# A change to a kernel

A Trainium2 kernel in raw Bass. Each change is traced through the code before it is run; then its result is given, and at the end why.

## The inputs

From the reference program:

~~~python
D_MODEL = 1024
BATCH = 1
SEQ = 256
DEPTH = 2
MEM_LEN = 256
ROPE_THETA = 500000.0
ROPE_FRAC = 4
LN_EPS = 1e-5
NEG_INF = -1e30
DEEPNORM_ALPHA = (2 * DEPTH) ** 0.25
DEEPNORM_BETA = (8 * DEPTH) ** -0.25
A_HEADS = 4
A_QK_DIM = D_MODEL // 32
A_V_DIM = 2 * A_QK_DIM
A_QBLK = 128
B_HEADS = 6
B_HEAD_DIM = D_MODEL // 16
B_GROUPS = ((128, 1), (512, 4), (2048, 16))
C_HEADS = 4
C_K_DIM = 3 * D_MODEL // 64
C_V_DIM = 3 * D_MODEL // 32
C_GATE_RANK = 16
C_GATE_TAU = 16.0
C_CHUNK = 16
IN_SPLITS = (
    A_HEADS * 2 * A_QK_DIM, A_HEADS * 2 * A_QK_DIM, A_HEADS * A_V_DIM,
    B_HEADS * B_HEAD_DIM, B_HEADS * B_HEAD_DIM, B_HEADS * B_HEAD_DIM,
    C_HEADS * C_K_DIM, C_HEADS * C_K_DIM, C_HEADS * C_V_DIM, C_HEADS * C_V_DIM,
    C_GATE_RANK,
)
IN_BOUNDS = tuple(int(c) for c in np.cumsum((0,) + IN_SPLITS))
IN_COLS = IN_BOUNDS[-1]
VALUE_SLOTS = (2, 5, 8)
XA_HEADS = 4
XA_HEAD_DIM = D_MODEL // XA_HEADS
N_EXPERTS = 8
TOP_K = 2
F_MOE = 7 * D_MODEL // 2
~~~

The reference program's inputs, by name, type and shape:

~~~text
x: float32 [1, 256, 1024]
mem: float32 [1, 256, 1024]
positions: int32 [1, 256]
w_in: float32 [2, 1024, 3088]
lam_q1: float32 [2, 32]
lam_k1: float32 [2, 32]
lam_q2: float32 [2, 32]
lam_k2: float32 [2, 32]
diff_norm_g: float32 [2, 64]
gla_wa2: float32 [2, 16, 192]
gla_ba: float32 [2, 192]
gla_norm_g: float32 [2, 96]
w_out: float32 [2, 1024, 1024]
ln_mix_g: float32 [2, 1024]
ln_mix_b: float32 [2, 1024]
xa_wq: float32 [2, 1024, 1024]
xa_wkv: float32 [2, 1024, 2048]
xa_wo: float32 [2, 1024, 1024]
ln_xa_g: float32 [2, 1024]
ln_xa_b: float32 [2, 1024]
ffd_w13: float32 [1, 1024, 5632]
ffd_w2: float32 [1, 2816, 1024]
moe_router: float32 [1, 1024, 8]
moe_w13: float32 [1, 8, 1024, 7168]
moe_w2: float32 [1, 8, 3584, 1024]
ln_ffn_g: float32 [2, 1024]
ln_ffn_b: float32 [2, 1024]
~~~

## The kernel

This version passes the check below. Parts that the changes do not touch are left out, as marked.

~~~python
import math
from contextlib import ExitStack
import numpy as np
import concourse.bass as bass
from concourse import mybir
F32 = mybir.dt.float32
I32 = mybir.dt.int32
F32R = mybir.dt.float32r
ALU = mybir.AluOpType
ACT = mybir.ActivationFunctionType
AX = mybir.AxisListType.X
P = 128
D = 1024
S = 256
T = S // P
KC = D // P
N = 512
# ... lines 18 to 31 left out
F_DENSE = 2816
NE, F_MOE = 8, 3584
EXTRA = 3
ROPE = 8
RAW_SLOTS = 7
DENSE_SLOTS = 5
SPLIT_SLOTS = 3
RAW_ORDER = (6, 4, 0, 1, 2, 5, 3)
HALF = KC * N // 2
IN_P, KV_P, OUT_P, Q_P, O_P = 6, 4, 2, 2, 2
MIX_PANELS = IN_P + KV_P + OUT_P + Q_P + O_P
FFN_CHUNKS = -(-F_DENSE // N)
W2_P = -(-(F_DENSE // P) // 4)
L1 = MIX_PANELS + 2 * FFN_CHUNKS + W2_P
# ... lines 46 to 69 stand in the diff
            homes[l, n, g] = (("h_qk", "dec_early", "tr", "dec_late"),
                              ("ring", "o_tok", "qk", "dec_early"),
                              ("dec_late", "h_gate", "ring", "qk"))[stage][at]
    return homes
HIGH_HOME = high_homes()
HIGH_BEFORE = {name: max((m for m in SPLIT_HALVES[:i] if HIGH_HOME[m] == HIGH_HOME[name]), default=None)
               for i, name in enumerate(SPLIT_HALVES)}
# ... lines 77 to 88 left out
def shape_constants():
    i = np.arange(P)
    q = np.arange(S).reshape(T, P).T
    k = np.arange(S)
# ... lines 93 to 99 left out
    for v in range(LEVELS):
        half = (P // 2) >> v
        block = i // (2 * half)
        lower = (i // half) % 2 == 0
        level[:, v, :] = (block[:, None] == block[~lower][None, :]) & lower[:, None]
# ... lines 105 to 113 left out
def bass_decoder(nc, a, out):
    ctx = ExitStack()
    with ctx:
        def sb(name, shape, dt=F32):
            return ctx.enter_context(nc.sbuf_tensor(name, shape, dt))
        def sem(name):
            return ctx.enter_context(nc.semaphore(name))
        with ExitStack() as scope:
            ring_r = scope.enter_context(nc.sbuf_tensor("ring_r", [P, RAW_SLOTS, HALF], F32R))
        ring = sb("ring", [P, RAW_SLOTS, HALF])
# ... lines 124 to 127 left out
        ident, before, ones, place = (square[:, n, :] for n in range(4))
# ... lines 129 to 154 left out
        with ExitStack() as scope:
            def sbe(name, shape, dt=F32):
                return scope.enter_context(nc.sbuf_tensor(name, shape, dt))
# ... lines 158 to 161 left out
            xe_hi = sbe("xe_hi", [P, KC, P], F32R)
            xe_lo = sbe("xe_lo", [P, KC, P], F32R)
# ... lines 164 to 171 left out
            backT = sbe("backT", [P, T * P], F32R)
        with ExitStack() as scope:
            def twin(name, shape):
# ... lines 175 to 181 stand in the diff
        late = sb("late", [P, 4 * KC * N])[:, :]
        xT = sb("xT", [P, KC, S])
        tr = late[:, 0:4096].rearrange("p (b s) -> p b s", b=16)
        kT = late[:, 4096:6144].rearrange("p (c s) -> p c s", c=KC)
        v_mem = late[:, 6144:8192].rearrange("p (t d) -> p t d", t=T)
        o_tok = late[:, 8192:10240].rearrange("p (t d) -> p t d", t=T)
# ... lines 188 to 190 left out
        x_hi = xT_r[:, :, :]
        x_lo = late_r[:, 0:2048].rearrange("p (c s) -> p c s", c=KC)
        xa_lo = [late_r[:, c0:c0 + D].rearrange("p (c s) -> p c s", c=KC) for c0 in (11264, 4096)]
        gla_sq = late[:, 14336:15360].rearrange("p (t n) -> p t n", t=T)[:, :, 0:CH * CV]
        pT_cross = dec[:, 0:2, :].rearrange("p v (c s) -> p (v c) s", c=4)
# ... lines 196 to 201 stand in the diff
        h_hi = h_r[:, :, :].rearrange("p t n -> p (t n)")[:, 0:F_DENSE // P * S].rearrange("p (c s) -> p c s", s=S)
        h_lo = late_r[:, 2048:2048 + F_DENSE // P * S].rearrange("p (c s) -> p c s", s=S)
        q_tok = h[:, :, 0:D]
        o_xa = h[:, :, D:2 * D]
        cpad = sb("cpad", [P, T, 3 * CH, 64])
        qk = sb("qk", [P, 2, 2, 2 * S])
        spare = ring[:, RAW_SLOTS - 1, :]
        st = spare[:, 0:8 * P].rearrange("p (b h s) -> p b h s", b=4, h=2)
# ... lines 210 to 216 stand in the diff
        mask_a = sb("mask_a", [P, T, S])
        mask_b = sb("mask_b", [P, T, S])
        level = sb("level", [P, LEVELS, P // 2], I32)
        lamv = sb("lamv", [P, DEPTH, 4, AQ])
        g_a = sb("g_a", [P, DEPTH, AV])
# ... lines 222 to 224 left out
        w_rank = sb("w_rank", [P, DEPTH, KC, CR])
# ... lines 226 to 231 left out
        wr_split = sb("wr_split", [P, 2, KC, CR], F32R)
        wr_hi, wr_lo = (wr_split[:, m, :, :] for m in range(2))
# ... lines 234 to 240 stand in the diff
        sums = sb("sums", [P, 4 * UNITS])
        rsum = sb("rsum", [P, 4 * UNITS])
        ps = ctx.enter_context(nc.psum_tensor("ps", [P, 8, N], F32))
# ... lines 244 to 249 left out
        dense_in = [sem(f"dense_in{s}") for s in range(DENSE_SLOTS)]
        dense_used = sem("dense_used")
        dense_hi, dense_lo = sem("dense_hi"), sem("dense_lo")
# ... lines 253 to 256 left out
        tp_taken = [sem(f"tp_taken{b}") for b in range(4)]
# ... lines 258 to 266 left out
        rope_done = sem("rope_done")
# ... lines 268 to 313 left out
        pstep = sem("pstep")
# ... lines 315 to 317 left out
        TURN = {"x0": 0, "mem": 1}
# ... lines 319 to 344 left out
        def raw_half(l, n, g):
            return dense_view(ring[:, HALF_AT[l, n, g] % DENSE_SLOTS, :], l, n, g)
# ... lines 347 to 351 left out
        def high_chunk(l, n, g, c):
            view = high_half(l, n, g)
            return view[:, c // 2, c % 2, :] if HIGH_HOME[l, n, g] in high_split else view[:, c, :]
        def low_half(l, n, g):
            return dense_view(ring_r[:, HALF_AT[l, n, g] % DENSE_SLOTS, :], l, n, g)
        def half_view(buffer, q, slots):
            return buffer[:, q % slots, :].rearrange("p (c n) -> p c n", c=4 if q < 4 * MOE_PAIRS else 2)
        def piece_bank(i):
            return (1, 1, 5, 7, 5, 2, 3, 1)[i]
# ... lines 361 to 372 left out
        def wait_used(engine, index):
# ... lines 374 to 379 left out
            elif IN_P <= n < IN_P + KV_P:
                engine.wait_ge(kv_psum, 2 * KV_P * l + 2 * (n - IN_P) + 2)
# ... lines 382 to 388 left out
        block = ctx.enter_context(nc.Block())
        @block.sync
        def _(sp):
# ... lines 392 to 397 left out
            sp.dma_start(raw_half(*SPLIT_HALVES[0])[:, 2:4, :], dense_src(*SPLIT_HALVES[0])[:, 2:4, :])\
                .then_inc(dense_in[0], 16)
# ... lines 400 to 425 left out
            def dense(l, n):
                for g in range(1 if n == L1 - 1 else 2):
                    at = HALF_AT[l, n, g]
                    if at == 0:
                        continue
                    if at >= DENSE_SLOTS:
                        wait_used(sp, at - DENSE_SLOTS)
                    sp.dma_start(raw_half(l, n, g), dense_src(l, n, g)).then_inc(dense_in[at % DENSE_SLOTS], 16)
# ... lines 434 to 436 left out
            for l in range(DEPTH):
                for n in range(L1 if l == 0 else MIX_PANELS):
                    dense(l, n)
                    if l == 0 and n == 1:
                        sp.dma_start(mem_tok, a["mem"][0].rearrange("(t p) d -> p t d", p=P)).then_inc(mem_in, 16)
# ... lines 442 to 469 left out
            for q, slot in enumerate(RAW_ORDER):
                if slot < DENSE_SLOTS:
                    wait_used(sp, max(i for i in range(len(DENSE_HALVES)) if i % DENSE_SLOTS == slot))
                elif slot == DENSE_SLOTS:
                    wait_used(sp, max(HALF_AT[name] for name in SPLIT_HALVES if HIGH_HOME[name] == "ring"))
# ... lines 475 to 486 left out
            for m, (t, at) in enumerate(((0, slice(0, D)), (1, slice(0, N)), (1, slice(N, D)))):
                sp.wait_ge(ln_done, T * 5 + m + 1)
                sp.dma_start(out[0].rearrange("(t p) d -> p t d", p=P)[:, t, at], acc[:, t, at]).then_inc(out_done, 16)
            sp.wait_ge(out_done, 16 * 3)
        @block.gpsimd
        def _(pool):
# ... lines 493 to 496 left out
            def clear(parity):
                pool.memset(qk[:, parity, :, :], 0.0).then_inc(zeros_ready, 1)
# ... lines 499 to 516 left out
        @block.scalar
        def _(act):
# ... lines 519 to 523 left out
            def take(l, n, t, dst, signal):
# ... lines 525 to 527 left out
                act.copy(dst, ps[:, b, :]).then_inc(signal, 1)
# ... lines 529 to 532 left out
            def turn(m, dst, tiles=range(T)):
                for t in tiles:
                    b = 2 * t
                    act.wait_ge(tp_ready[b], m + 1)
# ... lines 537 to 547 stand in the diff
                    k = dense_splits[0]
                    name = SPLIT_HALVES[k]
                    at = HALF_AT[name]
                    act.wait_ge(dense_in[at % DENSE_SLOTS], 16 * (at // DENSE_SLOTS + 1))
                    if HIGH_BEFORE[name]:
                        wait_used(act, HALF_AT[HIGH_BEFORE[name]])
                    act.copy(high_half(*name), as_high(raw_half(*name), *name)).then_inc(dense_hi, 1)
                    dense_splits[0] += 1
            def take_piece(l, i):
                act.wait_ge(kv_psum, 2 * KV_P * l + i + 1)
                act.copy(piece_out(i), ps[:, piece_bank(i), :]).then_inc(kv_act, 1)
            for n, (dst, src) in enumerate((
# ... lines 560 to 563 left out
            def first_high():
                act.wait_ge(first_in, 16)
                act.copy(high_half(*SPLIT_HALVES[0])[:, 0:2, :], raw_half(*SPLIT_HALVES[0])[:, 0:2, :]).then_inc(first_hi, 1)
            def rest_high():
                act.wait_ge(dense_in[0], 16)
                act.copy(high_half(*SPLIT_HALVES[0])[:, 2:4, :], raw_half(*SPLIT_HALVES[0])[:, 2:4, :]).then_inc(dense_hi, 1)
                dense_splits[0] += 1
            turn_split(TURN["x0"], (0,), (0,))
            first_high()
            turn_split(TURN["x0"], (0,), (1,))
            rest_high()
            def high(q, i, first=False):
                act.wait_ge(raw_in[q % RAW_SLOTS], 96 * i + 16 * (q // RAW_SLOTS + 1))
                if not first:
                    act.wait_ge(half_used, ITEM_HALVES * i + (q + 1))
                act.copy(w_hi[:, q % SPLIT_SLOTS, :], ring[:, RAW_ORDER[q % RAW_SLOTS], :]).then_inc(hi_ready, 1)
            turn_split(TURN["x0"], (1,))
            split_high(3)
            act.wait_ge(angles, 1)
            act.activation(trig[:, :, :, :], angr[:, :, :, :], ACT.Sin).then_inc(trig_ready, 1)
            for l in range(DEPTH):
                for n in range(IN_P):
                    take(l, n, 0, h[:, 0, n * N:(n + 1) * N], h_act)
# ... lines 587 to 600 stand in the diff
                        act.wait_ge(lam_dots, l + 1)
                        act.activation(lams[:, 0:2], lams[:, 0:2], ACT.Exp).then_inc(lam_exps, 1)
                    if n == 3:
# ... lines 604 to 610 stand in the diff
                        if l == 0:
                            act.wait_ge(pstep, 2)
                        else:
# ... lines 614 to 616 left out
                        act.copy(cpad[:, :, CH:2 * CH, 0:CK],
                                 h[:, :, C_K:C_VAL].rearrange("p t (h k) -> p t h k", h=CH)).then_inc(cqk_ready, 1)
                for r in (0, 2):
                    act.wait_ge(tr_psum[r], 2 * l + 1)
                    act.copy(tr[:, 2 * r:2 * r + 2, :], ps[:, 4 + r, :].rearrange("p (b s) -> p b s", b=2))\
                        .then_inc(tr_sb[r], 1)
                for r in (4, 6):
                    act.wait_ge(tr_psum[r % 4], 2 * l + 2)
                    act.copy(tr[:, 2 * r:2 * r + 2, :], ps[:, 4 + r % 4, :].rearrange("p (b s) -> p b s", b=2))\
                        .then_inc(tr_sb[r % 4], 1)
                def exps(u):
                    act.wait_ge(max_ready, UNITS * l + u + 1)
                    for i in range(4):
                        w = P * ((u if u < 4 else i) % 2 + 1)
                        ins = act.activation(s4[:, u % 2, i, 0:w], s4[:, u % 2, i, 0:w], ACT.Exp,
# ... lines 632 to 637 stand in the diff
                    act.wait_ge(turn_ready, UNITS * l + u + 1)
                    c0, c1 = (0, 2) if u < 4 and u % 2 == 0 else (2, 6) if u < 4 else (0, 6)
                    if c0 == 0:
                        ins = act.copy(pT[:, 0:2, :], ps[:, 2, 0:2 * P].rearrange("p (c s) -> p c s", c=2))
                        if c1 > 2:
                            done(ins)
                    if c1 == 6:
                        ins = act.copy(pT[:, 2:6, :], ps[:, 3, :].rearrange("p (c s) -> p c s", c=4))
                    ins.then_inc(turn_taken, 1)
                    if u in (0, 4, 6):
                        take_piece(l, (0, None, None, None, 2, None, 4)[u])
                    if u == 4:
                        act.wait_ge(dec_diff, l + 1)
# ... lines 651 to 659 stand in the diff
                act.wait_ge(level_scores, GSTEPS * (l + 1))
                for hp in range(2):
                    act.copy(stx[:, :, hp, :], ps[:, 4 + 2 * hp, 0:S].rearrange("p (b s) -> p b s", b=2))\
# ... lines 663 to 667 left out
                split_high(1)
                turn_split(TURN["mix", l])
                take_piece(l, 7)
                split_high(2)
                turn_split(TURN["x1", l], (0,))
                split_high(3)
# ... lines 674 to 679 left out
                def cross_turned(t):
                    act.wait_ge(xturn_ready, T * l + t + 1)
                    act.copy(pT_cross, ps[:, 4 + 2 * t:6 + 2 * t, :].rearrange("p b (c s) -> p (b c) s", c=4))\
                        .then_inc(xturn_taken, 1)
                def take_q(n):
                    take(l, IN_P + KV_P + OUT_P + n, 0, q_tok[:, 0, n * N:(n + 1) * N], q_act)
                take_q(0)
                turn_split(TURN["x1", l], (1,))
                take_q(1)
                turn(TURN["q", l], xT, (0,))
                split_high(2)
                cross_exps(0)
                split_high(1)
                cross_turned(0)
                turn(TURN["q", l], xT, (1,))
                split_high(1)
# ... lines 696 to 703 left out
                else:
                    def turn_second(g):
                        act.wait_ge(tp_ready[2 + g], TURN["x2", l] + 1)
                        act.copy(xT[:, 4 * g:4 * g + 4, P:2 * P],
                                 ps[:, 2 * g, :].rearrange("p (c s) -> p c s", c=4)).then_inc(tp_taken[2 + g], 1)
# ... lines 709 to 745 left out
            def misc(j, i, dst, groups, signal):
# ... lines 747 to 749 left out
                act.copy(dst, ps[:, 6 + b, 0:groups * P].rearrange("p (c s) -> p c s", c=groups)).then_inc(signal, 1)
# ... lines 751 to 755 left out
            def take_y(i):
                for n in range(2):
# ... lines 758 to 761 left out
                    act.copy(y_hi[:, n * N:(n + 1) * N], ps[:, 4 + n, :]).then_inc(y_high, 1)
# ... lines 763 to 785 left out
            last = act.value_load(table_i[0:1, 4:5], min_val=NE - 1, max_val=NE + EXTRA - 1)
# ... lines 787 to 797 left out
        def _(dve):
# ... lines 799 to 812 left out
            def turn(m, dst, tiles=range(T)):
                for t in tiles:
                    b = 2 * t + 1
                    dve.wait_ge(tp_ready[b], m + 1)
                    dve.tensor_copy(dst[:, 4:8, t * P:(t + 1) * P],
                                    ps[:, 4 + b, :].rearrange("p (c s) -> p c s", c=4)).then_inc(tp_taken[b], 1)
# ... lines 819 to 821 left out
            def layer_norm(k, xx, t, of_squares=None, parts=1):
# ... lines 823 to 830 left out
                done(dve.scalar_tensor_tensor(xx, xx, mv[:, t, 0:1], ln_gb[:, 0, :], ALU.subtract, ALU.mult))
                l, s = divmod(k, 3)
                dve.wait_ge(rstd_ready, POWERS * l + 4 + T * s + t)
                for m in range(parts):
                    at = slice(m * D // parts, (m + 1) * D // parts)
                    done(dve.scalar_tensor_tensor(xx[:, at], xx[:, at], rstd[:, t:t + 1], ln_gb[:, 1, at], ALU.mult, ALU.add))
                    dve.sem_inc(ln_done, 1)
            def residual(l, n0, n, t):
# ... lines 839 to 841 left out
                xs = x[:, t, n * N:(n + 1) * N]
                done(dve.scalar_tensor_tensor(xs, xs, ALPHA, ps[:, b, :], ALU.mult, ALU.add))
# ... lines 844 to 858 stand in the diff
                    name = SPLIT_HALVES[k]
                    dve.wait_ge(dense_hi, k + 1)
                    dve.tensor_tensor(as_high(low_half(*name), *name), as_high(raw_half(*name), *name),
                                      high_half(*name).bitcast(F32), ALU.subtract).then_inc(dense_lo, 1)
                    dense_splits[0] += 1
            def take_piece(l, i):
                dve.wait_ge(kv_psum, 2 * KV_P * l + i + 1)
                dve.tensor_copy(piece_out(i), ps[:, piece_bank(i), :]).then_inc(kv_dve, 1)
            def low(q, i):
                dve.wait_ge(hi_ready, ITEM_HALVES * i + (q + 1))
                dve.tensor_tensor(w_lo[:, q % SPLIT_SLOTS, :], ring[:, RAW_ORDER[q % RAW_SLOTS], :],
                                  w_hi[:, q % SPLIT_SLOTS, :].bitcast(F32), ALU.subtract).then_inc(lo_ready, 1)
            def first_low(chunks):
                return dve.tensor_tensor(low_half(*SPLIT_HALVES[0])[:, chunks, :], raw_half(*SPLIT_HALVES[0])[:, chunks, :],
                                         high_half(*SPLIT_HALVES[0])[:, chunks, :].bitcast(F32), ALU.subtract)
            turn_split(TURN["x0"], (0,))
# ... lines 875 to 877 left out
            first_low(slice(2, 4)).then_inc(dense_lo, 1)
            dense_splits[0] += 1
            turn_split(TURN["x0"], (1,))
            split_low(3)
# ... lines 882 to 886 left out
            done(dve.tensor_scalar(ang[:, 1, :, :], ang[:, 1, :, :], MAGIC, None, ALU.subtract))
# ... lines 888 to 895 left out
            def rope(base, heads, width, pairs, stride):
# ... lines 897 to 905 left out
                for t in range(T):
                    dve.tensor_tensor(x1[:, t], w[0][:, t], w[1][:, t], ALU.subtract)
                    ins = dve.tensor_tensor(x2[:, t], w[2][:, t], w[3][:, t], ALU.add)
                done(ins)
            def level_exponents(v):
                half = (P // 2) >> v
                sums_v = decay_sum[:, :, :, :].rearrange("p a t s -> p (a t s)").rearrange("p (n w) -> p n w", w=2 * half)
                dve.tensor_tensor(dec[:, v, :].rearrange("p (n w) -> p n w", w=2 * half), sums_v,
                                  sums_v[:, :, half - 1:half].to_broadcast([P, 2 * S // (2 * half), 2 * half]),
                                  ALU.subtract)
            for l in range(DEPTH):
                lam_init = 0.8 - 0.6 * math.exp(-0.3 * l)
                for n in range(IN_P):
                    if l == 1 and n == 0:
                        layer_norm(2, x, 1)
# ... lines 921 to 933 stand in the diff
                        done(dve.tensor_tensor(lamp[:, :, :], lv[:, :, 0, :], lv[:, :, 1, :], ALU.mult))
                        done(dve.tensor_reduce(lams[:, 0:2], lamp[:, :, :], AX, ALU.add))
                        dve.sem_inc(lam_dots, 1)
                        done(dve.tensor_scalar(g_a[:, l, :], g_a[:, l, :], 1.0 - lam_init, None, ALU.mult))
                    if n == 2:
                        dve.wait_ge(h_act, IN_P * l + 3)
# ... lines 940 to 942 left out
                        dve.sem_inc(rope_done, 1)
                    if n == 3:
# ... lines 945 to 952 left out
                        done(dve.tensor_tensor(lams[:, 2:3], lams[:, 1:2], lams[:, 0:1], ALU.subtract))
# ... lines 954 to 957 left out
                            dve.wait_ge(pstep, 2)
                        zh = zz.rearrange("p a (t h k) -> p a t h k", t=T, h=CH)
# ... lines 960 to 965 stand in the diff
                            for t in range(T):
                                ins = dve.tensor_tensor_scan(decay_sum[:, pair, t, :], ones, tr[:, 14 + pair, t * P:(t + 1) * P],
# ... lines 968 to 972 left out
                        dve.tensor_tensor(d7[:, :, 0, :], decay_sum[:, :, 0, :],
                                          decay_sum[:, :, 0, P - 1:P].to_broadcast([P, 2, P]), ALU.subtract)
                        done(dve.tensor_copy(d7[:, :, 1, :], decay_sum[:, :, 1, :]))
# ... lines 976 to 1021 left out
                oa = o_tok[:, :, 0:S].rearrange("p t (h k) -> p t h k", h=AH)
                for u in range(UNITS):
                    if u + 1 < UNITS:
# ... lines 1025 to 1032 stand in the diff
                        dve.wait_ge(pv_done, UNITS * l + 4)
                        done(dve.tensor_copy(o_tok[:, :, 0:S], ps[:, 0, :].rearrange("p (t n) -> p t n", t=T)))
                        dve.sem_inc(oa_taken, 1)
                    if u == 5:
                        done(dve.tensor_tensor(oa_sq, o_tok[:, :, 0:S], o_tok[:, :, 0:S], ALU.mult))
                        done(dve.tensor_reduce(var[:, :].rearrange("p (t h) -> p t h", t=T),
                                               oa_sq.rearrange("p t (h k) -> p t h k", h=AH), AX, ALU.add))
# ... lines 1040 to 1047 left out
                def dilated_output():
                    done(dve.reciprocal(rsum[:, 16:28], sums[:, 16:28]))
                    for t in range(T):
                        rv = rsum[:, 16 + t:28:2].unsqueeze(2).to_broadcast([P, BH, BD])
                        done(dve.tensor_tensor(o_tok[:, t, S:S + BH * BD].rearrange("p (h k) -> p h k", h=BH),
# ... lines 1053 to 1055 left out
                def products(s):
                    half = P if s > LEVELS else P >> s
                    qs, ks = (qk_all[:, 2 * S * n:2 * S * (n + 1)].rearrange("p (m w) -> p m w", w=2 * half) for n in range(2))
# ... lines 1059 to 1064 left out
                    if s <= LEVELS:
                        into = qk[:, s % 2, 0, :].rearrange("p (b h n i) -> p b h n i", b=4, h=2, i=half)
                        for hp in range(2):
                            r = slice(64 * hp, 64 * hp + 64)
                            q4, d4 = (v[r, :, upper].rearrange("p (b n) i -> p b n i", b=4) for v in (qs, ds))
                            dve.tensor_tensor(into[r, :, hp], q4, d4, ALU.mult)
                    else:
                        dve.tensor_tensor(qk[:, s % 2, 0, 0:S].rearrange("p (m i) -> p m i", i=half), qs[:, :, upper],
                                          ds[:, :, upper], ALU.mult)
                    dve.tensor_tensor(qk[:, s % 2, 1, :].rearrange("p (m w) -> p m w", w=2 * half)[:, :, lower],
                                      ks[:, :, lower], ds[:, :, lower], ALU.mult).then_inc(level_ready, 1)
                def combine(s):
# ... lines 1077 to 1081 left out
                    else:
                        half = P >> s
                        n = P // (2 * half)
                        into = st.rearrange("p b h (n w) -> p (b h) n w", n=n)[:, :, :, half:]
                        mask = level[:, s - 1, :].rearrange("p (n i) -> p n i", n=n).unsqueeze(1).to_broadcast([P, 8, n, half])
                        ins = dve.copy_predicated(into, mask,
                                                  ps[:, level_bank(s), :].rearrange("p (m n i) -> p m n i", m=8, n=n))
# ... lines 1089 to 1099 stand in the diff
                split_low(1)
                for t in range(T):
# ... lines 1102 to 1104 left out
                for t in range(T):
                    dve.wait_ge(rstd_ready, POWERS * l + t + 2)
                    oc = o_tok[:, t, S + BH * BD:D].rearrange("p (h k) -> p h k", h=CH)
                    done(dve.tensor_tensor(oc, ps[:, 2 + t, 0:CH * CV].rearrange("p (h k) -> p h k", h=CH),
                                           rstd[:, 4 * t:4 * t + 4].unsqueeze(2).to_broadcast([P, CH, CV]), ALU.mult))
                    oc = o_tok[:, t, S + BH * BD:D]
# ... lines 1111 to 1113 left out
                turn_split(TURN["mix", l], (0,))
                split_low(1)
                turn_split(TURN["mix", l], (1,))
                split_low(2)
                out_p = IN_P + KV_P
                residual(l, out_p, 0, 0)
                split_low(1)
# ... lines 1121 to 1123 left out
                turn_split(TURN["x1", l], (0,))
                split_low(1)
                residual(l, out_p, 1, 1)
                split_low(1)
                layer_norm(3 * l, x, 1)
                split_low(1)
                turn_split(TURN["x1", l], (1,))
                def take_q(n):
                    take(l, IN_P + KV_P + OUT_P + n, 1, q_tok[:, 1, n * N:(n + 1) * N], q_dve)
# ... lines 1133 to 1177 left out
                else:
# ... lines 1179 to 1188 left out
                    def scale(t, g):
                        at = slice(g * N, (g + 1) * N)
# ... lines 1191 to 1233 left out
                if l == 0:
                    for n in range(FFN_CHUNKS + 1):
# ... lines 1236 to 1253 left out
                        if n >= 1:
                            m = n - 1
                            c = min(4, F_DENSE // P - 4 * m)
                            for t in range(T):
                                at = (slice(None), slice(4 * m, 4 * m + c), slice(t * P, (t + 1) * P))
                                dve.wait_ge(h_split, 2 * m + t + 1)
                                dve.tensor_tensor(h_lo[at],
                                                  ps[:, 4 + 2 * (m % 2) + t, 0:c * P].rearrange("p (c s) -> p c s", c=c),
                                                  h_hi[at].bitcast(F32), ALU.subtract).then_inc(hT_sb[t], 1)
# ... lines 1263 to 1294 left out
            def misc_low(j, i, hi, lo, split, count):
                b = j % 2
                dve.wait_ge(split, count)
                dve.tensor_tensor(lo, ps[:, 6 + b, :].rearrange("p (c s) -> p c s", c=4), hi.bitcast(F32),
                                  ALU.subtract).then_inc(misc_taken[b], 1)
# ... lines 1300 to 1343 left out
            def take_y(i, halves=range(2)):
                for n in halves:
                    dve.wait_ge(y_high, 2 * i + (n + 1))
                    dve.tensor_tensor(y_lo[:, n * N:(n + 1) * N], ps[:, 4 + n, :], y_hi[:, n * N:(n + 1) * N].bitcast(F32),
                                      ALU.subtract).then_inc(y_split, 1)
# ... lines 1349 to 1390 left out
            item(0, first=True)
            n_items = dve.value_load(table_i[0:1, 0:1], min_val=NE, max_val=NE + EXTRA)
            last = dve.value_load(table_i[0:1, 4:5], min_val=NE - 1, max_val=NE + EXTRA - 1)
            with dve.Fori(1, n_items) as i:
                item(i)
            take_y(last)
            for t in range(T):
                for n in range(2):
                    add_up(last, 2 * t + n, last_banks=True)
            for n in range(2):
                dve.wait_ge(added[n], 2 * last + 2)
# ... lines 1402 to 1407 left out
        @block.tensor
        def _(pe):
            def turn_tile(m, src, t):
                for g in range(2):
                    b = 2 * t + g
                    if m:
                        pe.wait_ge(tp_taken[b], m)
# ... lines 1415 to 1417 left out
                    ins.then_inc(tp_ready[b], 1)
            def turned(m, t):
# ... lines 1420 to 1428 stand in the diff
                elif m == 0:
                    pe.wait_ge(dense_hi, SPLIT_AT[l, n, g] + 1)
                if m == 2:
                    pe.wait_ge(dense_lo, SPLIT_AT[l, n, g] + 1)
            STEPS = 24
            def gemm(l, n, tiles=range(T), steps=range(STEPS)):
                u = acc_use(l, n)
                _, _, w = w_panel(l, n).shape
                for t in tiles:
# ... lines 1438 to 1440 left out
                    for step in steps:
# ... lines 1442 to 1444 left out
                        p, q = HI_LO[m]
                        k = 4 * g + c
                        if p == 1 and MIX_PANELS - O_P <= n < MIX_PANELS:
                            lhs = xa_lo[t][:, k, :]
                        else:
                            lhs = (x_hi, x_lo)[p][:, k, t * P:(t + 1) * P]
                        weights = low_half(l, n, g)[:, c, :] if q else high_chunk(l, n, g, c)
                        ins = pe.matmul(ps[:, b, 0:w], lhs, weights, start=(step == 0), stop=(step == STEPS - 1))
# ... lines 1453 to 1459 left out
            def piece(l, i, chunks=range(KC)):
# ... lines 1461 to 1470 left out
                for step in chunks:
                    if n < 2:
                        block, c0 = divmod(step, 4)
                        parts = (2 * c0, 2 * c0 + 1)
                    else:
                        parts = (step,)
# ... lines 1477 to 1491 stand in the diff
                    ins.then_inc(kv_psum, 1)
            def keep_warm(count):
# ... lines 1494 to 1501 left out
            for l in range(DEPTH):
                if l == 0:
                    pe.wait_ge(tp_taken[0], TURN["x0"] + 1)
# ... lines 1505 to 1510 left out
                    pe.wait_ge(tp_taken[2], TURN["x0"] + 1)
                    gemm(l, 0, (1,), range(12))
                    pe.wait_ge(tp_taken[1], TURN["x0"] + 1)
                    gemm(l, 0, (0,), range(12, STEPS))
                    pe.wait_ge(tp_taken[3], TURN["x0"] + 1)
# ... lines 1516 to 1529 left out
                        turn_tile(TURN["mem"], mem_tok, t)
                gemm(l, 2)
                if l == 0:
                    pe.wait_ge(tp_taken[0], TURN["mem"] + 1)
# ... lines 1534 to 1565 left out
                pe.wait_ge(rope_done, l + 1)
# ... lines 1567 to 1668 left out
                for s in range(GSTEPS):
# ... lines 1670 to 1676 left out
                    if s == 0:
                        for pair in range(2):
                            for t in range(T):
                                b = 2 * pair + t
                                at = slice(t * P, (t + 1) * P)
# ... lines 1682 to 1685 left out
                    elif s <= LEVELS:
                        for b in range(4):
                            at = slice(b * P, (b + 1) * P)
# ... lines 1689 to 1799 left out
                if l == 0:
# ... lines 1801 to 1825 left out
                    def w2(i, t):
                        n, g = L1 - W2_P + i // 2, i % 2
                        weights = (high_half(l, n, g), low_half(l, n, g))
# ... lines 1829 to 1838 left out
                    last = F_DENSE // P // 2 - 1
                    by_tile = last + 1 - LAST_SLOTS
                    for b in range(4):
                        pe.wait_ge(acc_taken[b], acc_use(l, MIX_PANELS + 2 * FFN_CHUNKS - 1) // 2 + 1)
# ... lines 1843 to 1862 left out
                else:
# ... lines 1864 to 1872 left out
                    def router(t, g):
                        pe.wait_ge(tp_taken[2 * t + g], TURN["x2", l] + 1)
# ... lines 1875 to 1879 left out
                    def rank(t):
                        pe.wait_ge(chosen_ready, t + 1)
                        at = ps[:, 5 - t, 0:NE]
# ... lines 1883 to 1949 left out
            def products(i, q, bank, x_hi, x_lo, chunks, cols, awaited=True):
# ... lines 1951 to 2027 left out
            last = pe.value_load(table_i[0:1, 4:5], min_val=NE - 1, max_val=NE + EXTRA - 1)
# ... lines 2029 to 2051 left out
~~~

## The check

Each version is built for the chip and then run in the instruction-level simulator with its race detector on. The run must end, and the outputs must be finite and agree with the reference within bounds. A version can fail by a data race, a semaphore race, a deadlock, NaN or inf, wrong values, a read of memory that it has not written, or a refusal by the build. The simulator fills memory that was never written with NaN and refuses most reads of bytes that still belong to an earlier tile.

## Change 1, to the kernel above

~~~diff
--- before.py
+++ after.py
@@ -46,24 +46,29 @@
 L1_ACC = MIX_PANELS - KV_P + 2 * FFN_CHUNKS
 DENSE_HALVES = [(l, n, g) for l in range(DEPTH) for n in range(L1 if l == 0 else MIX_PANELS)
                 for g in range(1 if n == L1 - 1 else 2)]
-SPLIT_HALVES = [(l, n, g) for l, n, g in DENSE_HALVES if not IN_P <= n < IN_P + KV_P]
+SPLIT_HALVES = DENSE_HALVES
 HALF_AT = {name: i for i, name in enumerate(DENSE_HALVES)}
 SPLIT_AT = {name: i for i, name in enumerate(SPLIT_HALVES)}
 HIGH_SLOTS = 5
 LAST_SLOTS = 4
+IN_HOMES = (("spare", "o_tok", "dec_late", "ring", "qk", "spare", "o_tok", "ring", "v_mem", "qk", "keys", "probs"),
+            ("qk", "spare", "o_tok", "dec_late", "ring", "spare", "o_tok", "dec_late", "v_mem", "qk", "keys", "probs"))
+KV_HOMES = ("o_tok", "ring", "v_mem", "spare", "ring", "h_qk", "xT", "ring")
 def high_homes():
     homes = {}
     turn = 0
     for l, n, g in SPLIT_HALVES:
-        if n < IN_P or n >= MIX_PANELS:
+        if n < IN_P:
+            homes[l, n, g] = IN_HOMES[l][2 * n + g]
+        elif n < IN_P + KV_P:
+            homes[l, n, g] = KV_HOMES[2 * (n - IN_P) + g]
+        elif n >= MIX_PANELS:
             if (n, g) == (MIX_PANELS, 0):
                 homes[l, n, g] = "tr"
                 turn = 0
                 continue
             homes[l, n, g] = ("spare", "o_tok", "dec_late", "ring", "qk")[turn % HIGH_SLOTS]
             turn += 1
-            if n < IN_P and 2 * n + g >= 4 and homes[l, n, g] == "dec_late":
-                homes[l, n, g] = "keys"
         else:
             stage = (n - IN_P - KV_P) // 2
             at = 2 * ((n - IN_P - KV_P) % 2) + g
@@ -175,7 +180,7 @@
                 return scope.enter_context(nc.sbuf_tensor(name, shape, F32R))
             late_r = twin("late_r", [P, 4 * KC * N])[:, :]
             xT_r = twin("xT_r", [P, KC, S])
-            twin("memT_r", [P, KC, S])
+            memT_hi = twin("memT_r", [P, KC, S])[:, :, :]
             h_r = twin("h_r", [P, T, IN_COLS])
             twin("cpad_r", [P, T, 3 * CH, 64])
             qk_r = twin("qk_r", [P, 2, 2, 2 * S])
@@ -196,6 +201,7 @@
         mem_tok = late[:, 6144:8192].rearrange("p (t d) -> p t d", t=T)
         sg = s4[:, 0, :, :].rearrange("p i k -> p (i k)").rearrange("p (t n) -> p t n", t=T)
         memT = sb("memT", [P, KC, S])
+        memT_lo = sb("memT_lo", [P, KC, S], F32R)[:, :, :]
         centred = memT[:, 0:D // S, :].rearrange("p c s -> p (c s)")
         h = sb("h", [P, T, IN_COLS])
         hflat = h[:, :, :].rearrange("p t n -> p (t n)")
@@ -210,7 +216,8 @@
         stx = spare[:, 8 * P:12 * P].rearrange("p (b h s) -> p b h s", b=2, h=2)
         high = {"spare": ring_r[:, RAW_SLOTS - 1, :], "ring": ring_r[:, DENSE_SLOTS, :], "o_tok": late_r[:, 8192:10240], "dec_late": late_r[:, 12288:14336],
                 "qk": qk_r[:, :, :, :].rearrange("p m n s -> p (m n s)"), "tr": late_r[:, 2048:4096],
-                "dec_early": late_r[:, 10240:12288], "keys": late_r[:, 4096:6144]}
+                "dec_early": late_r[:, 10240:12288], "keys": late_r[:, 4096:6144], "v_mem": late_r[:, 6144:8192],
+                "probs": late_r[:, 14336:16384], "xT": xT_r[:, :, :].rearrange("p c s -> p (c s)")}
         high_split = {"h_qk": h_r[:, :, A_Q:B_VAL].rearrange("p t (s n) -> p s t n", s=2)[:, :, :, 0:N],
                       "h_gate": h_r[:, :, 2 * D:3 * D].rearrange("p t (s n) -> p s t n", s=2)}
         pT = qk[:, 0, :, :].rearrange("p n s -> p (n s)").rearrange("p (c s) -> p c s", c=8)
@@ -234,7 +241,7 @@
         rankT = late[0:CR, 2048:2048 + S]
         decay_sum = sb("decay_sum", [P, 2, T, P])
         zz = dec[:, 0:3, 0:T * CH * CK]
-        oa_sq = spare[:, 0:T * S].rearrange("p (t n) -> p t n", t=T)
+        oa_sq = decay_sum[:, :, :, :].rearrange("p b t s -> p (b t s)").rearrange("p (t n) -> p t n", t=T)
         lamp = sb("lamp", [P, 2, AQ])
         lams = sb("lams", [P, 4])
         nmax = sb("nmax", [P, 2, 4])
@@ -537,11 +544,11 @@
                     act.copy(dst[:, 0:4, t * P:(t + 1) * P],
                              ps[:, 4 + b, :].rearrange("p (c s) -> p c s", c=4)).then_inc(tp_taken[b], 1)
             dense_splits = [0]
-            def turn_split(m, tiles=range(T), groups=range(2)):
+            def turn_split(m, tiles=range(T), groups=range(2), high_into=x_hi):
                 for t in tiles:
                     for g in groups:
                         act.wait_ge(tp_ready[2 * t + g], m + 1)
-                        act.copy(x_hi[:, 4 * g:4 * g + 4, t * P:(t + 1) * P],
+                        act.copy(high_into[:, 4 * g:4 * g + 4, t * P:(t + 1) * P],
                                  ps[:, 4 + 2 * t + g, :].rearrange("p (c s) -> p c s", c=4)).then_inc(x_split, 1)
             def split_high(count):
                 for _ in range(count):
@@ -587,14 +594,19 @@
                     if l == 1 and n == 0:
                         turn_split(TURN["x3", l - 1], (1,))
                     if n == 1:
-                        split_high(4)
+                        split_high(2)
+                        if l == 0:
+                            turn_split(TURN["mem"], high_into=memT_hi)
+                        split_high(2)
                     if 2 <= n < IN_P - 2:
+                        if n == IN_P - 3:
+                            act.wait_ge(rope_done, l + 1)
                         split_high(2)
+                    if n == 5:
+                        split_high(1)
                     if n == 1:
                         act.wait_ge(rank_in, 16 * (l + 1))
                         act.copy(wr_hi, w_rank[:, l, :, :]).then_inc(wr_high, 1)
-                    if l == 0 and n == 1:
-                        turn(TURN["mem"], memT)
                     if n == 2:
                         act.wait_ge(rankT_psum, l + 1)
                         act.copy(rankT, ps[0:CR, 4, 0:S]).then_inc(rankT_sb, 1)
@@ -604,7 +616,9 @@
                         act.wait_ge(z_abs, l + 1)
                         done(act.activation(zz[:, 1, :], zz[:, 1, :], ACT.Exp, scale=-1.0))
                         act.activation(zz[:, 1, :], zz[:, 1, :], ACT.Ln, bias=1.0).then_inc(z_ln, 1)
+                        split_high(1)
                     if n == 4:
+                        split_high(1)
                         act.wait_ge(decT_psum, l + 1)
                         act.copy(tr[:, 14:16, :], ps[:, 6, :].rearrange("p (b s) -> p b s", b=2)).then_inc(decT_sb, 1)
                         act.wait_ge(h_dve, IN_P * l + 5)
@@ -632,6 +646,7 @@
                                              bias=nmax[:, u % 2, i:i + 1], accum_out=sums[:, 4 * u + i:4 * u + i + 1])
                     ins.then_inc(probs_ready, 1)
                 exps(0)
+                split_high(1)
                 for u in range(UNITS):
                     if u + 1 < UNITS:
                         exps(u + 1)
@@ -651,9 +666,12 @@
                         done(act.activation(dec, dec, ACT.Abs))
                     if u == 5:
                         act.activation(dec, dec, ACT.Exp, scale=-1.0).then_inc(dec_exp, 1)
+                    if u in (2, 3, 5):
+                        split_high(1)
                 act.activation(h[:, :, C_G:C_RANK], h[:, :, C_G:C_RANK], ACT.Silu).then_inc(gate_silu, 1)
                 split_high(1)
                 take_piece(l, 5)
+                split_high(1)
                 act.wait_ge(level_ready, (GSTEPS - 1) * l + 4)
                 split_high(1)
                 take_piece(l, 6)
@@ -844,15 +862,15 @@
                 dve.sem_inc(acc_taken[b], 1)
                 done(dve.bn_stats(stats[:, t, n, :], xs))
             x_turns, dense_splits = [0], [0]
-            def turn_split(m, tiles=range(T), low_into=None):
+            def turn_split(m, tiles=range(T), low_into=None, high=x_hi, low=x_lo):
                 for t in tiles:
                     for g in range(2):
                         x_turns[0] += 1
                         at = (slice(None), slice(4 * g, 4 * g + 4), slice(t * P, (t + 1) * P))
                         dve.wait_ge(x_split, x_turns[0])
-                        into = x_lo[at] if low_into is None else low_into[t][:, 4 * g:4 * g + 4, :]
+                        into = low[at] if low_into is None else low_into[t][:, 4 * g:4 * g + 4, :]
                         dve.tensor_tensor(into, ps[:, 4 + 2 * t + g, :].rearrange("p (c s) -> p c s", c=4),
-                                          x_hi[at].bitcast(F32), ALU.subtract).then_inc(tp_taken[2 * t + g], 1)
+                                          high[at].bitcast(F32), ALU.subtract).then_inc(tp_taken[2 * t + g], 1)
             def split_low(count):
                 for _ in range(count):
                     k = dense_splits[0]
@@ -921,13 +939,16 @@
                         split_low(1)
                         turn_split(TURN["x3", l - 1], (1,))
                     take(l, n, 1, h[:, 1, n * N:(n + 1) * N], h_dve)
+                    if l == 0 and n == 1:
+                        turn_split(TURN["mem"], high=memT_hi, low=memT_lo)
                     if n < IN_P - 2:
                         split_low(2)
+                    if n == 4:
+                        split_low(1)
                     if n == 1:
                         dve.wait_ge(wr_high, l + 1)
                         dve.tensor_tensor(wr_lo, w_rank[:, l, :, :], wr_hi.bitcast(F32), ALU.subtract).then_inc(wr_ready, 1)
                     if l == 0 and n == 1:
-                        turn(TURN["mem"], memT)
                         dve.wait_ge(const_in, 16 * CONSTS)
                     if n == 1:
                         lv = lamv[:, l, :, :].rearrange("p (m two) k -> p m two k", two=2)
@@ -960,6 +981,7 @@
                         for t in range(T):
                             ins = dve.tensor_tensor(cpad[:, t, 2 * CH:3 * CH, 0:CK], zh[:, 0, t], zh[:, 2, t], ALU.add)
                         ins.then_inc(decay_ready, 1)
+                        split_low(1)
                     if n == 4:
                         dve.wait_ge(decT_sb, l + 1)
                         for pair in range(2):
@@ -1025,8 +1047,13 @@
                         masked_max(u + 1)
                     if u < 4:
                         difference(u)
+                    if u < 2:
+                        split_low(1)
                     if u == 3:
                         take_piece(l, 1)
+                        split_low(1)
+                    if u == 4:
+                        split_low(1)
                     if u == 6:
                         take_piece(l, 3)
                     if u == 4:
@@ -1089,11 +1116,14 @@
                     done(ins)
                     dve.sem_inc(level_taken, 1)
                 products(1)
+                split_low(1)
                 dve.wait_ge(pv_done, UNITS * (l + 1))
                 for s in range(LEVELS + 1):
                     if s + 2 < GSTEPS:
                         products(s + 2)
                     combine(s)
+                    if s == 1:
+                        split_low(1)
                     if s == 1:
                         dilated_output()
                         dve.sem_inc(dilated_taken, 1)
@@ -1420,9 +1450,6 @@
                 for b in (2 * t, 2 * t + 1):
                     pe.wait_ge(tp_taken[b], m + 1)
             HI_LO = ((0, 0), (1, 0), (0, 1))
-            def raw_ready(l, n, g):
-                at = HALF_AT[l, n, g]
-                pe.wait_ge(dense_in[at % DENSE_SLOTS], 16 * (at // DENSE_SLOTS + 1))
             def part_ready(l, n, g, m):
                 if m == 0 and (l, n, g) == SPLIT_HALVES[0]:
                     pe.wait_ge(first_hi, 1)
@@ -1477,15 +1504,18 @@
                     for k in parts:
                         g, c = divmod(k, 4)
                         if c == 0 and t == 0 and (n >= 2 or block == 0):
-                            raw_ready(l, IN_P + n, g)
-                        weights = raw_half(l, IN_P + n, g)[:, c, :]
-                        if n < 2:
-                            ins = pe.matmul(ps[:, piece_bank(i), block * S:(block + 1) * S],
-                                            weights[:, (2 * t + block) * P:(2 * t + block + 1) * P], memT[:, k, :],
-                                            start=(k == 0), stop=(k == KC - 1))
-                        else:
-                            ins = pe.matmul(ps[:, piece_bank(i), :], memT[:, k, t * P:(t + 1) * P], weights,
-                                            start=(k == 0), stop=(k == KC - 1))
+                            pe.wait_ge(dense_lo, SPLIT_AT[l, IN_P + n, g] + 1)
+                        for m, (p, q) in enumerate(HI_LO):
+                            rows_of = (memT_hi, memT_lo)[p]
+                            weights = low_half(l, IN_P + n, g)[:, c, :] if q else high_chunk(l, IN_P + n, g, c)
+                            first, last = k == 0 and m == 0, k == KC - 1 and m == 2
+                            if n < 2:
+                                ins = pe.matmul(ps[:, piece_bank(i), block * S:(block + 1) * S],
+                                                weights[:, (2 * t + block) * P:(2 * t + block + 1) * P],
+                                                rows_of[:, k, :], start=first, stop=last)
+                            else:
+                                ins = pe.matmul(ps[:, piece_bank(i), :], rows_of[:, k, t * P:(t + 1) * P], weights,
+                                                start=first, stop=last)
                         if k == 3 and t == 1 and (n >= 2 or block == 1):
                             ins.then_inc(dense_used, 1)
                 if chunks[-1] == KC - 1:
~~~

### Trace

1. Hunks in order.
   - Tables: `SPLIT_HALVES = DENSE_HALVES`, with new `IN_HOMES` and `KV_HOMES`. The KV halves are now split high/low.
   - Twins: `memT_hi` names the existing `memT_r` twin.
   - Buffers: a new `memT_lo = sb("memT_lo", [P, KC, S], F32R)` stands between `memT` and `h`.
   - Homes: `v_mem`, `probs` and `xT` are added. `oa_sq` moves from `spare` to `decay_sum`.
   - ACT: `turn_split` gains `high_into`. The mem turn becomes a split, and `split_high` calls are spread out, with one wait on `rope_done`.
   - DVE: `turn_split` gains `high` and `low`, and `split_low` calls are spread out.
   - PE: `raw_ready` is removed. `piece` waits on `dense_lo` and issues three products per chunk.

2. Counts of splits. Layer 0 mix now has 16 panels, so 32 halves, 8 of them KV.
   - ACT before the unit loop in layer 0: `rest_high` 1, `split_high(3)` 3, n=1 gives 2+2, n=2 gives 2, n=3 gives 2+1, n=4 gives 1, n=5 gives 1. That makes 15. After `exps(0)` it is 16, u=2,3,5 give 19, and the one after `take_piece(l, 5)` joins the older calls.
   - Added ACT calls: n=5, n=3, n=4, after `exps(0)`, three at u, and one after piece 5. That is 8, equal to the 8 KV halves.
   - Added DVE calls: n=4, n=3, u=0, u=1, u=3, u=4, after `products(1)`, and s==1. Also 8.
   - The totals match.

3. Count of x splits. Does the mem split keep `x_split` in step? ACT increments it 4 times for mem (2 tiles, 2 groups). DVE's `x_turns[0]` also rises by 4 through its shared `turn_split`. ACT issues it after the x0 turns, and DVE likewise. The `tp_taken[b]` increments for mem now all come from DVE, one per bank. PE's `tp_taken[0] >= TURN["mem"] + 1` = 2 is met by x0 and mem. The counts agree.

4. `raw_ready` removed. Its wait was `dense_in`. The replacement `dense_lo >= SPLIT_AT + 1` follows DVE's wait `dense_hi >= k + 1`, which follows ACT's wait on `dense_in`. The high and low halves are therefore both present before PE reads. With m from 0 to 2, `start` is true at k=0, m=0 and `stop` at k=7, m=2, so one group per block remains well formed. The KV branch of `wait_used` uses `kv_psum`, and it is printed.

5. Operands of `piece`. `memT_hi`, `memT_lo`, `low_half` and `high_chunk` are all F32R, in SBUF, with 128 partitions. The output is at most 512 columns in one bank. `h_qk` has the 4-D view that `high_chunk` indexes by `c // 2, c % 2`. The operands are legal.

6. Which bytes do the twins name? The twin scope allocates, in order, `late_r`, `xT_r`, `memT_r`, `h_r`, `cpad_r`, `qk_r`, and frees them. The real tensors then follow: `late`, `xT`, `memT`, and now `memT_lo`, before `h`, `cpad` and `qk`. Before the change the two lists agreed, so each twin lay on its namesake. Nothing was added to the twin list.
   - `memT_lo` takes 8*256*4 = 8192 bytes.
   - Call the end of `memT` E. IN_COLS is 768 + 1152 + 384 + 768 + 16 = 3088, so `h` takes 2*3088*4 = 24704 bytes.
   - Twins: `h_r` E to E+24704, `cpad_r` (2*12*64*4 = 6144) to E+30848, `qk_r` (8192) to E+39040.
   - Real: `memT_lo` E to E+8192, `h` E+8192 to E+32896, `cpad` E+32896 to E+39040, `qk` from E+39040.
   - So `qk_r` covers the last 2048 bytes of `h` and exactly all of `cpad`, and none of `qk`. `h_r` begins on `memT_lo`.

7. Does any access meet this shift? `high["qk"]` is built on `qk_r`. `IN_HOMES[0]` puts index 4 (n=2, g=0) and index 9 (n=4, g=1) there. Before its n=3 block ACT has issued 4 + 4 + 2 + 2 = 12 halves, so half 9 is already copied into `qk_r`, which is `cpad`. At n == 3 DVE writes `cpad[:, t, 2 * CH:3 * CH, 0:CK]`, and PE reads half 9 only in `gemm(l, 4)`. The printed waits were laid out for `qk` and name no `cpad` release: ACT waits on `dense_in` and the previous user of the home. DVE's write waits on nothing that says `gemm` 4 has read half 9. That is an unordered access to one set of bytes, and the weights are overwritten as well.

8. A second meeting. `h_hi` is the first 5632 floats of `h_r`, 22528 bytes, which covers all of `memT_lo`. It is written in the layer 0 FFN. Layer 1 pieces read `memT_lo` afterwards, and nothing refills it, since the mem turn is under `l == 0`. Those values would be wrong even on a lucky schedule. `h_qk` and `h_gate` likewise land 8 KiB below their columns.

9. Space. The printed tensors give ring 57344, late 65536, xT, memT and memT_lo 24576, h 24704, cpad 6144 and qk 8192, in all 186496. The masks, small weights and `decay_sum` add roughly 11 KiB, and `x` and `ln_gb` are declared in left-out lines. The total cannot be formed. A refusal for space is possible but not shown.

10. `oa_sq` in `decay_sum`: 2*2*128 = 512 floats against T*S = 512, so it fits. `level_exponents` reads `decay_sum`, and its call sites are left out, so this stays open. DVE is the printed user on both sides.

11. Weighing. The counts and operands close. The 8 KiB inserted into only one of two paired allocation lists does not. The first meeting is in the layer 0 input panels, where ACT's `qk_r` copy and PE's read of it conflict with `cpad` writes ordered by nothing. The detector should report this before any value is compared. A refusal over space is the main alternative, and wrong values would follow otherwise. The forecast is a data race.

Verdict before the run: it fails with a data race (chance of passing: 12 in 100).

### Result

The version failed with a data race.

~~~text
RaceCondition: Single-core race (core 0)
WRITE(qk_r) without proper synchronization with prior op WRITE(cpad) which is Pool instruction #7, but this WRITE is only synchronized with Pool instructions through #5.
Prior Instruction I-1094 :  PL Memset out=[dt.float32@cpad_set+48:[[1536, 128], [64, 24], [1, 16]]] mode=Const constant=0  update:S[pstep]++1
Current Instruction I-1179 : ACT TensorCopy wait:S[dense_in4]>=16 out=[dt.float32r@qk_r_set:[[2048, 128], [1, 2048]]] in=[dt.float32@ring_set+8192:[[14336, 128], [1, 2048]]]  update:S[dense_hi]++1
~~~

## Trying a fix

Step 6 found it: `qk_r` covers `cpad`. The message's pair is ACT I-1179, copying half 4 (`dense_in4>=16`, home `qk`), and Pool memset I-1094. `memT_lo` needs space that leaves every twin's namesake in place; after `rsum` no printed SBUF tensor moves.

~~~diff
--- before.py
+++ after.py
@@ -202,5 +202,4 @@
         sg = s4[:, 0, :, :].rearrange("p i k -> p (i k)").rearrange("p (t n) -> p t n", t=T)
         memT = sb("memT", [P, KC, S])
-        memT_lo = sb("memT_lo", [P, KC, S], F32R)[:, :, :]
         centred = memT[:, 0:D // S, :].rearrange("p c s -> p (c s)")
         h = sb("h", [P, T, IN_COLS])
@@ -248,4 +247,5 @@
         sums = sb("sums", [P, 4 * UNITS])
         rsum = sb("rsum", [P, 4 * UNITS])
+        memT_lo = sb("memT_lo", [P, KC, S], F32R)[:, :, :]
         ps = ctx.enter_context(nc.psum_tensor("ps", [P, 8, N], F32))
         x_in, mem_in = sem("x_in"), sem("mem_in")
~~~

`h`, `cpad` and `qk` return to their twins, which also cures step 8. The failing version got past allocation with the same 8192 bytes, so space should hold. The risk is a fault that the first one hid: the `xT` home of half 18 against the mix turn's write of `x_hi`, `oa_sq` on `decay_sum`, or a wait cycle among the spread splits, all resting on left-out PE and DVE lines. A pass is somewhat likelier than not. Chance of passing: 64 in 100.

The patched version passed the check.

The run confirms that equal twin offsets remove the reported race, and that the forecast's hidden faults (the `xT` home, `oa_sq`, a wait cycle) do not show in the simulator; the patched version was not run on a chip. The patch cures the fault by layout, adds no wait and gives up no part of the change. Declaring `memT_lo` anywhere behind `qk` would also realign the printed twins. The forecast's doubts were guesses at left-out lines.

## Why change 1 failed

The `_r` twins from `late_r` to `qk_r` are allocated in one scope (`ring_r` has its own), and each must cover the same bytes as the real tensor that is declared afterwards. This rule comes from the code. Before the change, equal order and equal sizes in the two lists protected these lines: home "qk" lay on `qk` and did not touch `cpad`.

A chip is harmed too: by the Trainium skill's architecture page the engines run independently and synchronize only through semaphores, and the shifted layout itself makes weights and `cpad` overwrite each other.

The trace in hindsight. The forecast was right. Step 6 decided it, and its byte ranges recount correctly. Step 7 follows a later pair, half 9 against DVE's `cpad` write, and missed the reported one, half 4 against the Pool memset. Its words that DVE's write "waits on nothing" rest partly on left-out lines, so that pair is not proven by a run. Step 8's second fault, `h_hi` written over `memT_lo`, follows from the code but no run reported it; the patched version does not have it, since `h_r` again lies on `h`. Step 9's space doubt was settled by the first run, which got past allocation. The passing run settles, in the simulator, step 10's `oa_sq` doubt.

To carry over. When a tensor is added to a kernel that aliases buffers by allocating two parallel lists at equal offsets, recompute the offset of every later pair, then check each user of a shifted alias against the buffer it now covers.
